# A change to a kernel

A Trainium2 kernel in raw Bass. Each change is traced through the code before it is run; then its result is given, and at the end why.

## The inputs

From the reference program:

~~~python
D_MODEL = 1024
BATCH = 1
SEQ = 256
DEPTH = 2
HEAD_DIM = 128
QBLOCK = 128
A_HEADS = 4
A_KV_RANK = 256
IDX_HEADS = 4
IDX_DIM = 64
DSA_TOPK = 256
B_HEADS = 4
CMP_LEN = 32
CMP_STRIDE = 16
SEL_BLOCK = 64
N_SEL = 8
WINDOW = 512
C_HEADS = 8
NUM_BUCKETS = 32
MAX_DISTANCE = 128
D_FF = 2816
N_EXPERTS = 8
TOP_K = 2
EXPERT_FF = 3584
RMS_EPS = 1e-6
NEG_BIG = -1e30
N_EVEN = (DEPTH + 1) // 2
N_ODD = DEPTH // 2
EVEN_SPLITS = (A_HEADS * HEAD_DIM, A_KV_RANK, IDX_HEADS * IDX_DIM, IDX_DIM, IDX_HEADS,
               B_HEADS * HEAD_DIM, 6 * HEAD_DIM, 3 * B_HEADS)
EVEN_IN = sum(EVEN_SPLITS)
MIX_EVEN = (A_HEADS + B_HEADS) * HEAD_DIM
MIX_ODD = C_HEADS * HEAD_DIM
kernel_name = 'hybrid_dsa_nsa_stickbreak_moe'
_drawn_inputs = setup_inputs
def setup_inputs(seed: int = 0) -> dict:
    key = jax.random.key(seed)
    ks = jax.random.split(key, 32)
    f32 = jnp.float32
    def nrm(k, shape, scale):
        return jax.random.normal(k, shape, f32) * scale
    def gain(k, shape):
        return 1.0 + 0.02 * jax.random.normal(k, shape, f32)
    hd = HEAD_DIM
    return {
        'x': nrm(ks[0], (BATCH, SEQ, D_MODEL), 1.0),
        'rel_bias': nrm(ks[1], (NUM_BUCKETS, A_HEADS + B_HEADS), 0.2),
        'ev_norm_mix': gain(ks[2], (N_EVEN, D_MODEL)),
        'ev_w_in': nrm(ks[3], (N_EVEN, D_MODEL, EVEN_IN), D_MODEL ** -0.5),
        'ev_kv_norm': gain(ks[4], (N_EVEN, A_KV_RANK)),
        'ev_w_uk': nrm(ks[5], (N_EVEN, A_KV_RANK, hd), A_KV_RANK ** -0.5),
        'ev_w_uv': nrm(ks[6], (N_EVEN, A_KV_RANK, hd), A_KV_RANK ** -0.5),
        'ev_cmp_pos': nrm(ks[7], (N_EVEN, 2, CMP_LEN, hd), 0.02),
        'ev_cmp_w1': nrm(ks[8], (N_EVEN, 2, CMP_LEN * hd, hd), (CMP_LEN * hd) ** -0.5),
        'ev_cmp_w2': nrm(ks[9], (N_EVEN, 2, hd, hd), hd ** -0.5),
        'ev_w_out': nrm(ks[10], (N_EVEN, MIX_EVEN, D_MODEL), MIX_EVEN ** -0.5),
        'ev_norm_ffn': gain(ks[11], (N_EVEN, D_MODEL)),
        'ev_w_gate': nrm(ks[12], (N_EVEN, D_MODEL, D_FF), D_MODEL ** -0.5),
        'ev_w_up': nrm(ks[13], (N_EVEN, D_MODEL, D_FF), D_MODEL ** -0.5),
        'ev_w_down': nrm(ks[14], (N_EVEN, D_FF, D_MODEL), D_FF ** -0.5),
        'od_norm_mix': gain(ks[15], (N_ODD, D_MODEL)),
        'od_w_qkv': nrm(ks[16], (N_ODD, D_MODEL, 3 * MIX_ODD), D_MODEL ** -0.5),
        'od_w_out': nrm(ks[17], (N_ODD, MIX_ODD, D_MODEL), MIX_ODD ** -0.5),
        'od_norm_ffn': gain(ks[18], (N_ODD, D_MODEL)),
        'od_w_router': nrm(ks[19], (N_ODD, D_MODEL, N_EXPERTS), D_MODEL ** -0.5),
        'od_w_gate': nrm(ks[20], (N_ODD, N_EXPERTS, D_MODEL, EXPERT_FF), D_MODEL ** -0.5),
        'od_w_up': nrm(ks[21], (N_ODD, N_EXPERTS, D_MODEL, EXPERT_FF), D_MODEL ** -0.5),
        'od_w_down': nrm(ks[22], (N_ODD, N_EXPERTS, EXPERT_FF, D_MODEL), EXPERT_FF ** -0.5),
        'final_norm': gain(ks[23], (D_MODEL,)),
    }
def setup_inputs(seed=0):
    import zlib
    import numpy as np
    out = dict(_drawn_inputs(seed))
    spreads = {}
    factors = {'ev_kv_norm': 8.0,
     'ev_cmp_pos': 4.459,
     'od_norm_ffn': 2.718,
     'final_norm': 8.401,
     'od_norm_mix': 3.641}
    for name, (base, spread) in spreads.items():
        noise = np.random.default_rng([zlib.crc32(name.encode()), seed]).standard_normal(out[name].shape)
        drawn = base * np.exp(spread * noise) if base else spread * noise
        out[name] = __import__('jax').numpy.asarray(drawn.astype(out[name].dtype))
    for name, factor in factors.items():
        out[name] = (out[name] * factor).astype(out[name].dtype)
    return out
~~~

## The kernel

This version passes the check below. Parts that the changes do not touch are left out, as marked.

~~~python
from contextlib import ExitStack
import numpy as np
import concourse.bass as bass
from concourse import mybir
F32 = mybir.dt.float32
F32R = mybir.dt.float32r
ALU = mybir.AluOpType
ACT = mybir.ActivationFunctionType
AX = mybir.AxisListType
P = 128
SEQ = 256
D = 1024
KD = D // P
T = SEQ // P
HD = 128
AH = BH = 4
CH = 8
RANK = 256
IDX_DIM = 64
NB = 32
MAX_DIST = 128
CMP_LEN, CMP_STRIDE = 32, 16
NCMP = (SEQ - CMP_LEN) // CMP_STRIDE + 1
NCP = NCMP + 1
# ... lines 25 to 27 left out
NE = 8
# ... lines 29 to 33 left out
W = 512
# ... lines 35 to 42 left out
UNIT = 2048
R = 6
H = 3
FFN_CHUNKS = [(f, min(W, FF - f)) for f in range(0, FF, W)]
MOE_CHUNKS = [(f, min(W, EFF - f)) for f in range(0, EFF, W)]
def bucket_rows():
    dist = np.arange(SEQ)
    half = NB // 2
# ... lines 51 to 77 left out
def build(nc, x_d, rel_bias, ev_norm_mix, ev_w_in, ev_kv_norm, ev_w_uk, ev_w_uv, ev_cmp_pos, ev_cmp_w1,
          ev_cmp_w2, ev_w_out, ev_norm_ffn, ev_w_gate, ev_w_up, ev_w_down, od_norm_mix, od_w_qkv, od_w_out,
          od_norm_ffn, od_w_router, od_w_gate, od_w_up, od_w_down, final_norm, out_d):
    win = ev_w_in[0].rearrange("(p k) n -> p k n", k=KD)
# ... lines 82 to 89 left out
    U_CMP = len(units)
# ... lines 91 to 93 left out
    U_WO = [0, 0]
    U_WO[0] = len(units)
# ... lines 96 to 114 left out
    U_WO[1] = len(units)
# ... lines 116 to 137 left out
    with ExitStack() as ctx:
        def sb(name, shape, dt=F32):
            return ctx.enter_context(nc.sbuf_tensor(name, shape, dt))
        def sem(name):
            return ctx.enter_context(nc.semaphore(name))
        raw = sb("raw", [P, R, UNIT])
        hi = sb("hi", [P, H, UNIT], F32R)
# ... lines 145 to 151 stand in the diff
        arena_at = nc.sbuf_base
        sb("arena", [P, 2 * KD * SEQ])
        qT = nc.alloc_sbuf_tensor_at("qT", [P, 8, SEQ], F32, offset=arena_at)
        bias_kT = nc.alloc_sbuf_tensor_at("bias_kT", [P, 8, SEQ], F32, offset=arena_at + 4 * KD * SEQ)
        xs_hi = nc.alloc_sbuf_tensor_at("xs_hi", [P, T, D], F32R, offset=arena_at)
        xs_lo = nc.alloc_sbuf_tensor_at("xs_lo", [P, T, D], F32R, offset=arena_at + 4 * KD * SEQ)
# ... lines 158 to 171 stand in the diff
        pos_sb = sb("pos_sb", [CMP_LEN, 2, HD])
        posT = sb("posT", [P, 2, CMP_LEN])
        kv_gain = sb("kv_gain", [P, RANK])
        wr = sb("wr", [P, KD, NE])
        wr_hi = sb("wr_hi", [P, KD, NE], F32R)
        wr_lo = sb("wr_lo", [P, KD, NE], F32R)
# ... lines 178 to 186 stand in the diff
        expsum = sb("expsum", [P, 2, 4])
        inv = sb("inv", [P, 2, 4])
        top8 = sb("top8", [P, 8])
# ... lines 190 to 202 left out
        before = sb("before", [P, P])
        place = sb("place", [P, T, P], F32R)
# ... lines 205 to 208 left out
        ps = ctx.enter_context(nc.psum_tensor("ps", [P, 8, W], F32))
        iqT = kv[:, 0:2 * SEQ].rearrange("p (b s) -> p b s", b=2)
        ikT = kv[:, 2 * SEQ:3 * SEQ]
        akT = kv[:, 3 * SEQ:4 * SEQ]
        skT = kv[:, 4 * SEQ:5 * SEQ]
        wkT = kv[:, 5 * SEQ:6 * SEQ]
# ... lines 215 to 225 stand in the diff
        lo_ready = sem("lo_ready")
        units_used = sem("units_used")
        x_loaded = sem("x_loaded")
        gain_loaded = [sem(f"gain_loaded{i}") for i in range(5)]
        buckets_loaded = sem("buckets_loaded")
        small_loaded = sem("small_loaded")
# ... lines 232 to 243 left out
        bias_flipped = sem("bias_flipped")
        bias_copied = sem("bias_copied")
        bias_masked = sem("bias_masked")
        proj_copied = sem("proj_copied")
# ... lines 248 to 254 left out
        akv_copied = sem("akv_copied")
        idx_done = sem("idx_done")
        idx_relu = sem("idx_relu")
# ... lines 258 to 269 stand in the diff
        logits_ready = sem("logits_ready")
        exps_done = sem("exps_done")
        probs_ready = sem("probs_ready")
# ... lines 273 to 317 left out
        g_hT_ready = sem("g_hT_ready")
        dve_chain = sem("dve_chain")
        act_chain = sem("act_chain")
# ... lines 321 to 329 stand in the diff
        def key_bias(b):
            kind, t = BATCH[b]
            heads = slice(0, AH) if kind == "dsa" else slice(AH, AH + BH)
            if kind == "cmp":
                first = P * (1 - t) + CMP_LEN - 1
                return bias_kT[:, heads, first:first + CMP_STRIDE * (keys(b) - 1) + 1:CMP_STRIDE]
# ... lines 336 to 347 left out
        def unit3(ring, n):
            a, b = shape_of(n)
            return unit(ring, n).rearrange("p (a b) -> p a b", a=a)
# ... lines 351 to 356 left out
        def _(sp):
            for n, (pieces, a, b) in enumerate(units):
                if n >= R:
                    sp.wait_ge(lo_ready, n - R + 1)
                for src, d, cnt in pieces:
                    sp.dma_start(unit3(raw, n)[:, :, d:d + cnt], src).then_inc(raw_landed[n % R], 16)
            with sp.Fori(0, NE) as e:
                for i, (kind, c, q) in enumerate(moe_order):
                    n = U_MOE + i
                    sp.wait_ge(lo_ready, at(n - R + 1, e, PER))
                    if kind == "down":
                        src = moe_down[bass.ds(e, 1), c, :, 2 * q:2 * q + 2, :].rearrange("e p j n -> (e p) j n")
                    else:
                        view = moe_gate if kind == "gate" else moe_up
                        src = view[bass.ds(e, 1), :, 4 * q:4 * q + 4, W * c:W * c + W].rearrange(
                            "e p k f -> (e p) k f")
                    sp.dma_start(unit3(raw, n), src).then_inc(raw_landed[n % R], 16)
            sp.wait_ge(out_ready, T)
            sp.dma_start(out_d[0].rearrange("(t p) d -> p t d", p=P), work[:, 0:T, :]).then_inc(out_stored, 16)
# ... lines 376 to 380 left out
        def _(pool):
            pool.memset(ident[:], 0.0).then_inc(ident_ready, 1)
# ... lines 383 to 396 left out
            pool.dma_start(diag_d, diag_sb[:]).then_inc(diag_stored, 16)
            pool.wait_ge(diag_stored, 16)
            pool.dma_start(hankel, bass.AP(tensor=diag_d.tensor, offset=diag_d.offset,
                                           ap=[[1, P], [SEQ + P, CH], [1, SEQ]])).then_inc(hankel_loaded, 16)
# ... lines 401 to 432 left out
        def _(act):
            chain = [0]
            def link(ins):
                chain[0] += 1
                ins.then_inc(act_chain, 1)
                act.wait_ge(act_chain, chain[0])
# ... lines 439 to 441 left out
            act.dma_start(bucket_sb[:], buckets_d).then_inc(buckets_loaded, 16)
            act.dma_start(pos_sb[:], ev_cmp_pos[0].rearrange("j l d -> l j d")).then_inc(small_loaded, 16)
            act.dma_start(wuk[:], ev_w_uk[0].rearrange("(p k) d -> p k d", k=2)).then_inc(small_loaded, 16)
            act.dma_start(wuv[:], ev_w_uv[0].rearrange("(p k) d -> p k d", k=2)).then_inc(small_loaded, 16)
            act.dma_start(w2[:], ev_cmp_w2[0].rearrange("j p d -> p j d")).then_inc(small_loaded, 16)
            act.dma_start(kv_gain[:], row_to_all(ev_kv_norm[0])).then_inc(small_loaded, 16)
            act.dma_start(wr[:], od_w_router[0].rearrange("(p k) e -> p k e", k=KD)).then_inc(small_loaded, 16)
            act.dma_start(gain[:, 1, :], row_to_all(gains[1])).then_inc(gain_loaded[1], 16)
            done = [0]
            def split(n, e=None):
                act.wait_ge(raw_landed[n % R], at(landed(n), e, 16 * PER // R))
                if n >= H:
                    act.wait_ge(units_used, at(n - H + 1, e, PER))
                act.activation(unit(hi, n), unit(raw, n), ACT.Copy).then_inc(hi_ready, 1)
            def splits_to(n):
                while done[0] < n:
                    split(done[0])
                    done[0] += 1
# ... lines 460 to 473 left out
            act.activation(diag_sb[:], ps[0:CH, 7, 0:SEQ + P], ACT.Copy).then_inc(diag_copied, 1)
            splits_to(H)
            xT_high(0)
            def projected(g, n):
                splits_to(n + 2)
                act.wait_ge(units_used, n)
            projected(0, 2)
            act.activation(iqT, score_psum(0, SEQ)[:, 0:2, :], ACT.Copy).then_inc(proj_copied, 1)
            act.activation(ikT, ps[:, 1, 0:SEQ], ACT.Copy).then_inc(proj_copied, 1)
            projected(1, 4)
            act.activation(qT[:, 0:4, :], score_psum(2, SEQ), ACT.Copy).then_inc(proj_copied, 1)
            for a in range(4):
                act.wait_ge(bias_flipped, a + 1)
                act.activation(bias_kT[:, 2 * a:2 * a + 2, :], ps[:, 4 + a, :].rearrange("p (h s) -> p h s", h=2),
                               ACT.Copy).then_inc(bias_copied, 1)
            projected(2, 6)
            act.activation(tok[:], ps[:, 4:6, :], ACT.Copy).then_inc(proj_copied, 1)
            for i, t in enumerate((1, 0)):
# ... lines 492 to 495 left out
                act.activation(logit_tile(0, n), score_psum(6, n), ACT.Relu, scale=IDX_DIM ** -0.5)\
                    .then_inc(idx_relu, 1)
# ... lines 498 to 501 left out
            act.activation(qT[:, 4:8, :], score_psum(2, SEQ), ACT.Copy).then_inc(proj_copied, 1)
# ... lines 503 to 506 left out
            act.activation(rawT, score_psum(0, SEQ)[:, 0:2, :], ACT.Copy).then_inc(proj_copied, 1)
            act.activation(kv[:, 4 * SEQ:6 * SEQ].rearrange("p (b s) -> p b s", b=2),
                           score_psum(0, SEQ)[:, 2:4, :], ACT.Copy).then_inc(proj_copied, 1)
            act.wait_ge(akv_done, 1)
            act.activation(akT, ps[:, 5, 0:SEQ], ACT.Copy).then_inc(akv_copied, 1)
# ... lines 512 to 526 stand in the diff
                for h in range(4):
                    ins = act.activation(prob_tile(b, n)[:, h, :], logit_tile(b, n)[:, h, :], ACT.Exp,
                                         bias=negmax[:, b % 2, h:h + 1], accum_out=expsum[:, b % 2, h:h + 1])
                ins.then_inc(exps_done, 1)
            def copy_probT(b, n, bank):
                act.wait_ge(probT_done, b + 1)
                if n < P:
                    act.activation(probT[0:n, 0], ps[0:n, bank, :].rearrange("p (h q) -> p h q", h=4),
                                   ACT.Copy).then_inc(probT_copied, 1)
                else:
                    act.activation(probT[:, 0:n // P], ps[:, bank:bank + n // P, :].rearrange("p t (h q) -> p t h q", h=4),
                                   ACT.Copy).then_inc(probT_copied, 1)
            def heads_hi(g, heads, t, bank):
# ... lines 540 to 554 stand in the diff
                total = len(ffn_order(chunks))
                per_c = T * len(chunks)
                def to(n):
                    n = min(n, total)
                    if e is None:
                        splits_to(first + n)
# ... lines 561 to 570 left out
                for c, (g_end, u_end, d_end) in enumerate(ends):
                    w = chunks[c][1]
                    to(g_end + 2)
                    act.wait_ge(units_used, at(first + g_end, e, PER))
# ... lines 575 to 593 left out
            for g in range(6):
                splits_to(U_QKV + 2 * g + 4)
                act.wait_ge(units_used, U_QKV + 2 * g + 2)
                if g < 2:
                    act.activation(qT[:, 4 * g:4 * g + 4, :], score_psum(2 * g, SEQ), ACT.Copy, scale=SCALE)\
                        .then_inc(proj_copied, 1)
                elif g < 4:
                    act.activation(bias_kT[:, 4 * g - 8:4 * g - 4, :], score_psum(2 * g, SEQ), ACT.Copy)\
                        .then_inc(proj_copied, 1)
                else:
                    act.activation(v1[:, :, W * (g - 4):W * (g - 4) + W], ps[:, 2 * g - 8:2 * g - 6, :], ACT.Copy)\
                        .then_inc(proj_copied, 1)
            splits_to(U_WO[1] + H)
            def sigmoids(b):
# ... lines 608 to 612 left out
                act.activation(logit_tile(b, n), zt, ACT.Sigmoid, scale=-1.0).then_inc(rest_ready, 1)
# ... lines 614 to 616 left out
            for b in range(NSTICK):
# ... lines 618 to 621 left out
                act.wait_ge(pv_done, NBATCH + b + 1)
# ... lines 623 to 625 left out
            act.activation(wr_hi[:], wr[:], ACT.Copy).then_inc(wr_hi_ready, 1)
            xT_high(3)
            act.activation(xs_hi[:], work[:, 0:T, :], ACT.Copy).then_inc(xs_hi_ready, 1)
            for t in range(T):
                act.wait_ge(router_max, t + 1)
                act.activation(rexp[:, t], rlog[:, t, 0:NE], ACT.Exp, bias=rneg[:, t:t + 1]).then_inc(router_exp, 1)
            def gathered_high(e=None):
                for b in range(2):
                    act.wait_ge(gathered, at(b + 1 if e is None else b + 3, e, 2))
                    act.activation(xg_hi[:, 4 * b:4 * b + 4, :], ps[:, 2 + b, :].rearrange("p (k s) -> p k s", k=4),
                                   ACT.Copy).then_inc(xg_hi_ready, 1)
            def y_high(e=None):
                act.wait_ge(units_used, at(U_MOE if e is not None else U_MOE + NE * PER, e, PER))
                act.activation(y_hi, ps[:, 0:2, :].rearrange("p a n -> p (a n)"), ACT.Copy).then_inc(y_hi_ready, 1)
            fits = few(act)
            with act.If(fits):
                gathered_high()
                with act.Fori(0, NE) as e:
# ... lines 644 to 650 left out
                    for c, (g_end, u_end, d_end) in enumerate(GB):
                        to(g_end + 2)
                        act.wait_ge(units_used, at(U_MOE + g_end, e, PER))
                        if c:
                            act.wait_ge(g_h_done, at(c, e, NC))
                        act.activation(work[:, 0, 0:W], ps[:, 4 + 2 * c % 3, :], ACT.Silu).then_inc(g_silu_done, 1)
                        to(u_end + 2)
                        if c == 2:
                            act.wait_ge(placeT_done, at(1, e, 1))
                            act.activation(placeT[:], ps[:, 2, 0:SEQ], ACT.Copy).then_inc(placeT_ready, 1)
# ... lines 661 to 672 left out
        def _(dve):
            chain = [0]
            def link(ins):
                chain[0] += 1
                ins.then_inc(dve_chain, 1)
                dve.wait_ge(dve_chain, chain[0])
# ... lines 679 to 683 left out
            def splits_to(n):
                while done[0] < n:
                    split(done[0])
                    done[0] += 1
# ... lines 688 to 696 left out
            def norm(i, vcount):
                rms(i, lambda t: x[:, t, :], D, 0, vcount)
                dve.wait_ge(gain_loaded[i], 16)
                for t in range(T):
                    dve.scalar_tensor_tensor(out=work[:, t, :], in0=x[:, t, :], scalar=stat[:, 2 + t:3 + t],
                                             in1=gain[:, i % 2, :], op0=ALU.mult, op1=ALU.mult)\
                        .then_inc(xs_ready if i < 4 else out_ready, 1)
            def xT_low(i):
                for b in range(4):
                    dve.wait_ge(xT_hi_ready, 4 * i + b + 1)
                    dst = xT_lo[:, 2 * b:2 * b + 2, :]
# ... lines 708 to 713 stand in the diff
            splits_to(2)
            xT_low(0)
            splits_to(4)
# ... lines 717 to 722 stand in the diff
            for t in range(T):
                link(dve.tensor_tensor_reduce(work[:, 1, RANK * t:RANK * t + RANK], tok[:, t, 0:RANK],
                                              tok[:, t, 0:RANK], 1.0, 0.0, ALU.mult, ALU.add, stat[:, 4 + t:5 + t]))
            dve.tensor_scalar(stat[:, 4:6], stat[:, 4:6], 1.0 / RANK, EPS, ALU.mult, ALU.add).then_inc(var_ready, 1)
            def index_sum(i, t):
                n = P * (t + 1)
                dve.wait_ge(idx_relu, i + 1)
# ... lines 730 to 738 left out
            def top_keys(i, t):
                n = P * (t + 1)
                dve.wait_ge(idx_masked, i + 1)
                src = iscore[:, t, 0:n]
                for r in range(TOPK // 8):
                    link(dve.max(top8[:], src))
                    link(dve.match_replace(topw[:, 0:n], top8[:], src, TAKEN))
                    src = topw[:, 0:n]
                link(dve.tensor_tensor(iscore[:, t, 0:n], topw[:, 0:n], iscore[:, t, 0:n], ALU.is_equal))
# ... lines 748 to 750 left out
            link(dve.reciprocal(stat[:, 6:8], stat[:, 6:8]))
            dve.wait_ge(small_loaded, 16 * 6)
            for t in range(T):
# ... lines 754 to 791 stand in the diff
                dve.wait_ge(scores_done, b + 1)
                lt = logit_tile(b, n)
                link(dve.scalar_tensor_tensor(out=lt, in0=score_psum(2 * (b % 2), n), scalar=SCALE, in1=key_bias(b),
                                              op0=ALU.mult, op1=ALU.add))
                if kind == "dsa":
# ... lines 797 to 811 left out
            def heads_lo(i, heads, t, bank):
                dve.wait_ge(oT_hi_ready, i + 1)
                dve.tensor_tensor(xT_lo[:, heads, P * t:P * t + P], ps[:, bank, :].rearrange("p (h q) -> p h q", h=4),
                                  xT_hi[:, heads, P * t:P * t + P].bitcast(F32), ALU.subtract).then_inc(oT_ready, 1)
            dve.wait_ge(bias_masked, 1)
# ... lines 817 to 831 stand in the diff
                    dve.wait_ge(units_used, U_WO[layer] + 2 * n + 2)
                    for t in range(T):
                        xs = x[:, t, W * n:W * n + W]
                        link(dve.tensor_tensor(xs, xs, ps[:, 2 * n + t, :], ALU.add))
            add_out(0)
            splits_to(U_FFN + H - 1)
            norm(1, 3)
            xT_low(1)
            def ffn(chunks, first, e=None, cbase=0):
# ... lines 841 to 858 left out
                for c, (g_end, u_end, d_end) in enumerate(ends):
# ... lines 860 to 864 left out
                    dve.wait_ge(units_used, at(first + u_end, e, PER))
                    for t in range(T):
# ... lines 867 to 870 left out
                        dve.tensor_tensor(work[:, 1, W * t:W * t + w], work[:, 0, W * t:W * t + w],
                                          ps[:, 4 + (4 * c + 2 + t) % 3, 0:w], ALU.mult).then_inc(h_done, 1)
# ... lines 873 to 876 left out
                dve.wait_ge(units_used, at(first + total, e, PER))
# ... lines 878 to 895 left out
            def sticks(b):
                t, g = STICK[b]
                n = P * (t + 1)
                if b >= 2:
                    dve.wait_ge(probT_done, NBATCH + b - 1)
# ... lines 901 to 908 left out
                dve.tensor_tensor(pt, beta, pt, ALU.mult).then_inc(sticks_done, 1)
# ... lines 910 to 962 left out
            def add_scattered(i, e=None):
                first = 0 if e is not None else 4 * NE
# ... lines 965 to 976 left out
            with dve.If(fits):
                make_place()
                gathered_low()
                with dve.Fori(0, NE) as e:
# ... lines 981 to 987 left out
                    for c, (g_end, u_end, d_end) in enumerate(GB):
# ... lines 989 to 1007 left out
                        dve.tensor_tensor(hT_lo[:, :, 0:P], ps[:, 7, :].rearrange("p (j q) -> p j q", q=P),
                                          hT_hi[:, :, 0:P].bitcast(F32), ALU.subtract).then_inc(g_hT_ready, 1)
# ... lines 1010 to 1021 left out
        def _(pe):
            used = [0]
            def take(n, e=None):
                pe.wait_ge(lo_ready, at(n + 1, e, PER))
            def three(out, s_hi, s_lo, m_hi, m_lo, start, stop):
                pe.matmul(out, s_hi, m_hi, start=start, stop=False, skip_group_check=True)
                pe.matmul(out, s_hi, m_lo, start=False, stop=False, skip_group_check=True)
                return pe.matmul(out, s_lo, m_hi, start=False, stop=stop, skip_group_check=True)
            def project_T(first, blocks, bank, extra=None):
                for q in range(2):
                    n = first + q
                    take(n)
                    wh, wl = unit3(hi, n), unit3(lo, n)
# ... lines 1035 to 1048 left out
                    ins.then_inc(units_used, 1)
            def project(first, banks):
                for q in range(2):
                    n = first + q
                    take(n)
                    wh, wl = unit3(hi, n), unit3(lo, n)
# ... lines 1055 to 1059 left out
                    ins.then_inc(units_used, 1)
            def transpose_x(i):
                pe.wait_ge(xs_ready, 2 * i + 2)
                for b in range(4):
                    for k in range(2):
                        for t in range(T):
                            o = k * SEQ + t * P
                            ins = pe.transpose(ps[:, b, o:o + P], work[:, t, 2 * b + k::KD], ident[:])
                    ins.then_inc(xT_done, 1)
                pe.wait_ge(xT_ready, 4 * i + 4)
            pe.wait_ge(buckets_loaded, 32)
            pe.matmul(ps[0:CH, 7, 0:SEQ + P], rel_sb[:], bucket_sb[:], start=True, stop=True).then_inc(diag_done, 1)
# ... lines 1072 to 1081 stand in the diff
                                    start=True, stop=True)
                ins.then_inc(bias_flipped, 1)
            pe.wait_ge(bias_copied, 4)
            project(4, (4, 5))
            pe.wait_ge(proj_copied, 2)
            for i, t in enumerate((1, 0)):
                n = P * (t + 1)
                if i:
                    pe.wait_ge(idx_relu, i)
# ... lines 1091 to 1096 left out
            pe.wait_ge(proj_copied, 3)
# ... lines 1098 to 1106 left out
            pe.wait_ge(small_loaded, 16 * 6)
            for k in range(2):
                pe.matmul(ps[:, 5, 0:SEQ], wuk[:, k, :], latT[:, k, :], start=(k == 0), stop=(k == 1))
            for t in range(T):
                for k in range(2):
# ... lines 1112 to 1141 stand in the diff
                if b >= 2:
                    pe.wait_ge(logits_ready, b - 1)
                kT = {"dsa": akT, "sel": skT, "win": wkT, "cmp": ckT}[kind]
                out = score_psum(2 * (b % 2), n)
                for h in range(4):
                    hq = h if kind == "dsa" else AH + h
                    ins = pe.matmul(out[:, h, :], qT[:, hq, P * t:P * t + P], kT[:, 0:n], start=True, stop=True)
                ins.then_inc(scores_done, 1)
            def transpose_probs(b, b_tile, n, bank):
                for c in range(max(n // P, 1)):
                    m = min(n, P)
                    for h in range(4):
                        ins = pe.transpose(ps[0:m, bank + c, P * h:P * h + P], prob_tile(b_tile, n)[:, h, P * c:P * c + m],
                                           ident[:])
# ... lines 1156 to 1161 stand in the diff
                pe.wait_ge(probs_ready, b + 1)
# ... lines 1163 to 1169 stand in the diff
                for c in range(max(n // P, 1)):
                    m = min(n, P)
# ... lines 1172 to 1180 stand in the diff
                    project(U_WO[layer] + 2 * n, (2 * n, 2 * n + 1))
            project_out(0)
            transpose_x(1)
            def ffn(chunks, first, e=None, cbase=0):
# ... lines 1185 to 1187 left out
                def bank_free(c, i):
# ... lines 1189 to 1191 left out
                    pc, pi = gi // 4, gi % 4
                    pe.wait_ge(silu_done if pi < 2 else h_done, at(T * (cbase + pc) + pi % 2 + 1, e, per_c))
                def gate_or_up(c, base, i0, start_n):
                    w = chunks[c][1]
                    nk = UNIT // w
                    for q in range(cu[c][0]):
                        n = first + start_n + q
                        take(n, e)
                        wh, wl = unit3(hi, n), unit3(lo, n)
# ... lines 1201 to 1209 left out
                        ins.then_inc(units_used, 1)
# ... lines 1211 to 1220 left out
                def down(c, start_n):
                    w = chunks[c][1]
                    pe.wait_ge(hT_ready, at(T * (cbase + c) + T, e, per_c))
                    for q in range(cu[c][1]):
                        n = first + start_n + q
                        take(n, e)
                        wh, wl = unit3(hi, n), unit3(lo, n)
# ... lines 1228 to 1236 left out
                        ins.then_inc(units_used, 1)
# ... lines 1238 to 1253 left out
            pe.wait_ge(proj_copied, 9)
            project(U_QKV + 8, (0, 1))
            project(U_QKV + 10, (2, 3))
            def stick_scores(b):
                t, g = STICK[b]
                n = P * (t + 1)
                if b == 0:
                    pe.wait_ge(proj_copied, 11)
# ... lines 1262 to 1270 left out
            for b in range(NSTICK):
# ... lines 1272 to 1285 left out
                for h in range(4):
                    hd = 4 * g + h
                    for c in range(n // P):
                        ins = pe.matmul(ps[:, 2 + b % 2, P * h:P * h + P], v1[:, c, HD * hd:HD * hd + HD],
                                        probT[:, c, h, :], start=(h == 0 and c == 0), stop=(h == 3),
                                        skip_group_check=True)
# ... lines 1292 to 1323 left out
            def scatter(i, e=None):
                first = 0 if e is not None else 4 * NE
# ... lines 1326 to 1335 left out
            with pe.If(fits):
                gather()
                with pe.Fori(0, NE) as e:
                    def columns(c, base, which):
# ... lines 1340 to 1343 left out
                        for q in range(2):
                            n = U_MOE + base + q
                            take(n, e)
                            wh, wl = unit3(hi, n), unit3(lo, n)
# ... lines 1348 to 1352 left out
                    def rows(c, base):
                        pe.wait_ge(g_hT_ready, at(c + 1, e, NC))
                        for q in range(2):
                            n = U_MOE + base + q
                            take(n, e)
                            wh, wl = unit3(hi, n), unit3(lo, n)
# ... lines 1359 to 1408 left out
~~~

## The check

Each version is built for the chip and then run in the instruction-level simulator with its race detector on. The run must end, and the outputs must be finite and agree with the reference within bounds. A version can fail by a data race, a semaphore race, a deadlock, NaN or inf, wrong values, a read of memory that it has not written, or a refusal by the build. The simulator fills memory that was never written with NaN and refuses most reads of bytes that still belong to an earlier tile.

## Change 1, to the kernel above

~~~diff
--- before.py
+++ after.py
@@ -145,7 +145,10 @@
         lo = sb("lo", [P, H, UNIT], F32R)
         x = sb("x", [P, T, D])
         work = sb("work", [P, 4, D])
+        probT_at = nc.sbuf_base
         probT = sb("probT", [P, T, 4, P])
+        bucket_sb = nc.alloc_sbuf_tensor_at("bucket_sb", [NB, SEQ + P], F32, offset=probT_at)
+        diag_sb = nc.alloc_sbuf_tensor_at("diag_sb", [CH, SEQ + P], F32, offset=probT_at + 4 * (SEQ + P))
         xT_hi = sb("xT_hi", [P, KD, SEQ], F32R)
         xT_lo = sb("xT_lo", [P, KD, SEQ], F32R)
         gain = sb("gain", [P, 2, D])
@@ -158,14 +161,15 @@
         kv = sb("kv", [P, 9 * SEQ])
         tok = sb("tok", [P, T, W])
         latT = sb("latT", [P, T, SEQ])
+        hT_at = nc.sbuf_base
         hT_hi = sb("hT_hi", [P, 4, SEQ], F32R)
         hT_lo = sb("hT_lo", [P, 4, SEQ], F32R)
+        blk_tail = sb("blk_tail", [P, P])
+        blk = nc.alloc_sbuf_tensor_at("blk", [P, 4 * CMP_LEN * NCP + P], F32R, offset=hT_at)
         iscore = sb("iscore", [P, T, SEQ])
         ident = sb("ident", [P, P])
         flip = sb("flip", [P, P])
-        bucket_sb = sb("bucket_sb", [NB, SEQ + P])
         rel_sb = sb("rel_sb", [NB, CH])
-        diag_sb = sb("diag_sb", [CH, SEQ + P])
         wuk = sb("wuk", [P, 2, HD])
         wuv = sb("wuv", [P, 2, HD])
         w2 = sb("w2", [P, 2, HD])
@@ -178,9 +182,8 @@
         small = sb("small", [P, T, 16])
         gates = sb("gates", [P, T, 12])
         stat = sb("stat", [P, 8])
-        hid = sb("hid", [P, 2, NCP])
-        hid2 = sb("hid2", [P, 2, NCP])
-        hid3 = sb("hid3", [P, 2, NCP])
+        hid = sb("hid", [NCP, 2 * HD])
+        hidT = sb("hidT", [P, 2, NCP])
         ckT = sb("ckT", [P, NCP])
         cv = sb("cv", [NCP, HD])
         negmax = sb("negmax", [P, 2, 4])
@@ -215,11 +218,16 @@
         av = kv[:, 6 * SEQ:7 * SEQ].rearrange("p (t d) -> p t d", t=T)
         rawT = kv[:, 7 * SEQ:9 * SEQ].rearrange("p (j s) -> p j s", j=2)
         v1 = kv[:, 0:T * D].rearrange("p (t d) -> p t d", t=T)
-        blk_hi, blk_lo = (h[:].rearrange("p j s -> p (j s)").rearrange("p (j l n) -> p j l n", j=2, n=NCP)
-                          for h in (hT_hi, hT_lo))
+        hid2, hid3 = latT[0:NCP, 0, :], latT[0:NCP, 1, :]
+        def blk_part(part, j):
+            first = (2 * part + j) * CMP_LEN * NCP
+            return blk[:, first:first + CMP_LEN * NCP]
+        def blk_window(part, j, place):
+            first = ((2 * part + j) * CMP_LEN + place) * NCP
+            return blk[:, first:first + P]
         xg_hi, xg_lo = (h[:, 0:4, :].rearrange("p a (b s) -> p (a b) s", s=P) for h in (xT_hi, xT_lo))
         y_hi, y_lo = (h[:, 4:8, :].rearrange("p a s -> p (a s)") for h in (xT_hi, xT_lo))
-        topw = work[:, 3, 0:SEQ]
+        topw = rawT[:, 0, :]
         hankel = work[:, 2:4, :].rearrange("p a (b s) -> p (a b) s", s=SEQ)
         raw_landed = [sem(f"raw_landed{i}") for i in range(R)]
         hi_ready = sem("hi_ready")
@@ -258,12 +266,15 @@
         idx_summed = sem("idx_summed")
         idx_masked = sem("idx_masked")
         pos_done = sem("pos_done")
+        pos_copied = sem("pos_copied")
         blk_made = sem("blk_made")
         blk_hi_ready = sem("blk_hi_ready")
         blk_ready = sem("blk_ready")
         gelu_arg = sem("gelu_arg")
         gelu_exp = sem("gelu_exp")
         hid_ready = sem("hid_ready")
+        hidT_done = sem("hidT_done")
+        hidT_copied = sem("hidT_copied")
         ckv_done = sem("ckv_done")
         ckv_copied = sem("ckv_copied")
         scores_done = sem("scores_done")
@@ -321,9 +332,13 @@
         out_ready = sem("out_ready")
         out_stored = sem("out_stored")
         block = ctx.enter_context(nc.Block())
-        BATCH = [("dsa", 0), ("dsa", 1), ("sel", 0), ("win", 0), ("cmp", 0), ("sel", 1), ("win", 1), ("cmp", 1)]
-        GROUP = [0, 1, 2, 2, 2, 3, 3, 3]
+        BATCH = [("dsa", 0), ("sel", 0), ("win", 0), ("dsa", 1), ("sel", 1), ("win", 1), ("cmp", 0), ("cmp", 1)]
+        GROUP = [0, 2, 2, 1, 3, 3, 2, 3]
         NBATCH = len(BATCH)
+        def opens(b):
+            return GROUP[b] not in GROUP[:b]
+        def closes(b):
+            return GROUP[b] not in GROUP[b + 1:]
         def keys(b):
             kind, t = BATCH[b]
             return P * (t + 1) if kind != "cmp" else (NCMP - CMP_STRIDE // 2 if t == 0 else NCMP)
@@ -512,15 +527,8 @@
             act.activation(av, ps[:, 5, SEQ:W].rearrange("p (t d) -> p t d", t=T), ACT.Copy).then_inc(akv_copied, 1)
             for j in range(2):
                 act.wait_ge(blk_made, j + 1)
-                act.activation(blk_hi[:, j], work[:, 1, W * j:W * j + W].rearrange("p (l n) -> p l n", n=NCP),
-                               ACT.Copy).then_inc(blk_hi_ready, 1)
-            splits_to(U_WO[0])
-            act.wait_ge(gelu_arg, 1)
-            act.activation(hid3[:], hid2[:], ACT.Exp, scale=-2.0 * (2.0 / np.pi) ** 0.5).then_inc(gelu_exp, 1)
-            act.wait_ge(ckv_done, 1)
-            act.activation(ckT[:, 0:NCMP], ps[:, 4, 0:NCMP], ACT.Copy).then_inc(ckv_copied, 1)
-            act.activation(cv[0:NCMP, :], ps[0:NCMP, 5, 0:HD], ACT.Copy).then_inc(ckv_copied, 1)
-            splits_to(U_WO[0] + H)
+                act.activation(blk_part(0, j), work[:, 1, W * j:W * j + W], ACT.Copy).then_inc(blk_hi_ready, 1)
+            splits_to(U_CMP + 3)
             def exps(b):
                 act.wait_ge(logits_ready, b + 1)
                 n = keys(b)
@@ -540,15 +548,30 @@
                 act.activation(xT_hi[:, heads, P * t:P * t + P], ps[:, bank, :].rearrange("p (h q) -> p h q", h=4),
                                ACT.Copy).then_inc(oT_hi_ready, 1)
             exps(0)
+            splits_to(U_CMP + 4)
             exps(1)
+            splits_to(U_CMP + 5)
             for b in range(NBATCH):
                 copy_probT(b, keys(b), 4)
-                g = GROUP[b]
-                if b + 1 == NBATCH or GROUP[b + 1] != g:
+                if b == 3:
+                    act.wait_ge(ckv_done, 1)
+                    act.activation(ckT[:, 0:NCMP], ps[:, 7, 0:NCMP], ACT.Copy).then_inc(ckv_copied, 1)
+                    act.activation(cv[0:NCMP, :], ps[0:NCMP, 7, HD:2 * HD], ACT.Copy).then_inc(ckv_copied, 1)
+                if closes(b):
+                    g = GROUP[b]
                     act.wait_ge(pv_done, b + 1)
                     heads_hi(g, slice(4 * (g // 2), 4 * (g // 2) + 4), g % 2, 6 + g % 2)
                 if b + 2 < NBATCH:
                     exps(b + 2)
+                if b < 2:
+                    splits_to(U_CMP + 6 + b)
+                if b == 1:
+                    act.wait_ge(gelu_arg, 1)
+                    act.activation(hid3, hid2, ACT.Exp, scale=-2.0 * (2.0 / np.pi) ** 0.5).then_inc(gelu_exp, 1)
+                if b == 2:
+                    act.wait_ge(hidT_done, 1)
+                    act.activation(hidT[:], ps[:, 7, 2 * HD:2 * HD + 2 * NCP].rearrange("p (j n) -> p j n", j=2),
+                                   ACT.Copy).then_inc(hidT_copied, 1)
             splits_to(U_FFN + H - 1)
             def ffn(chunks, first, e=None, cbase=0):
                 pos, ends = [0], bounds(chunks)
@@ -708,6 +731,7 @@
                     dve.tensor_tensor(dst, ps[:, b, :].rearrange("p (k s) -> p k s", k=2),
                                       xT_hi[:, 2 * b:2 * b + 2, :].bitcast(F32), ALU.subtract).then_inc(xT_ready, 1)
             dve.memset(root[:], 1.0)
+            dve.memset(blk_tail[:], 0.0)
             dve.memset(ones[:], 1.0).then_inc(ones_ready, 1)
             dve.wait_ge(x_loaded, 16)
             norm(0, 1)
@@ -717,6 +741,8 @@
             dve.wait_ge(proj_copied, 2)
             link(dve.tensor_copy(small[:], ps[:, 1, SEQ:SEQ + 32].rearrange("p (t n) -> p t n", t=T)))
             dve.tensor_scalar(small[:, :, 0:4], small[:, :, 0:4], 0.5, None, ALU.mult).then_inc(small_copied, 1)
+            dve.wait_ge(pos_done, 1)
+            dve.tensor_copy(posT[:], ps[:, 6, 0:2 * CMP_LEN].rearrange("p (j l) -> p j l", j=2)).then_inc(pos_copied, 1)
             splits_to(8)
             dve.wait_ge(proj_copied, 4)
             dve.wait_ge(xT_done, 4)
@@ -754,38 +780,35 @@
                 dve.scalar_tensor_tensor(out=tok[:, t, 0:RANK], in0=tok[:, t, 0:RANK], scalar=stat[:, 6 + t:7 + t],
                                          in1=kv_gain[:], op0=ALU.mult, op1=ALU.mult).then_inc(lat_ready, 1)
             splits_to(10)
-            dve.wait_ge(bias_flipped, 4)
-            top_keys(0, 1)
-            splits_to(12)
-            top_keys(1, 0)
-            dve.wait_ge(pos_done, 1)
-            link(dve.tensor_copy(posT[:], ps[:, 7, 0:2 * CMP_LEN].rearrange("p (j l) -> p j l", j=2)))
-            dve.wait_ge(proj_copied, 7)
+            dve.wait_ge(pos_copied, 1)
+            dve.wait_ge(proj_copied, 6)
             half = CMP_STRIDE
             for j in range(2):
-                blk = work[:, 1, W * j:W * j + W].rearrange("p (l n) -> p l n", n=NCP)
+                both = work[:, 1, W * j:W * j + W].rearrange("p (l n) -> p l n", n=NCP)
                 src = rawT[:, j, :].rearrange("p (n l) -> p l n", l=half)
-                dve.memset(blk[:, :, NCMP:NCP], 0.0)
+                dve.memset(both[:, :, NCMP:NCP], 0.0)
                 for a in range(2):
-                    ins = dve.tensor_tensor(blk[:, half * a:half * a + half, 0:NCMP], src[:, :, a:a + NCMP],
+                    ins = dve.tensor_tensor(both[:, half * a:half * a + half, 0:NCMP], src[:, :, a:a + NCMP],
                                             posT[:, j, half * a:half * a + half].unsqueeze(2)
                                             .broadcast_to([P, half, NCMP]), ALU.add)
                 ins.then_inc(blk_made, 1)
             for j in range(2):
                 dve.wait_ge(blk_hi_ready, j + 1)
-                dve.tensor_tensor(blk_lo[:, j], work[:, 1, W * j:W * j + W].rearrange("p (l n) -> p l n", n=NCP),
-                                  blk_hi[:, j].bitcast(F32), ALU.subtract).then_inc(blk_ready, 1)
-            splits_to(U_WO[0])
-            dve.wait_ge(units_used, U_WO[0])
-            link(dve.tensor_copy(hid[:], ps[:, 7, 64:64 + 2 * NCP].rearrange("p (j n) -> p j n", j=2)))
-            link(dve.tensor_tensor(hid2[:], hid[:], hid[:], ALU.mult))
-            link(dve.tensor_scalar(hid2[:], hid2[:], 0.044715, 1.0, ALU.mult, ALU.add))
-            dve.tensor_tensor(hid2[:], hid2[:], hid[:], ALU.mult).then_inc(gelu_arg, 1)
-            dve.wait_ge(gelu_exp, 1)
-            link(dve.tensor_scalar(hid3[:], hid3[:], 1.0, None, ALU.add))
-            link(dve.reciprocal(hid3[:], hid3[:]))
-            dve.tensor_tensor(hid[:], hid[:], hid3[:], ALU.mult).then_inc(hid_ready, 1)
-            splits_to(U_WO[0] + H)
+                dve.tensor_tensor(blk_part(1, j), work[:, 1, W * j:W * j + W], blk_part(0, j).bitcast(F32),
+                                  ALU.subtract).then_inc(blk_ready, 1)
+            splits_to(U_CMP + 3)
+            dve.wait_ge(blk_made, 2)
+            top_keys(1, 0)
+            def gelu():
+                dve.wait_ge(units_used, U_CMP + 4)
+                link(dve.tensor_copy(hid[:], ps[0:NCP, 7, 0:2 * HD]))
+                link(dve.tensor_tensor(hid2, hid[:], hid[:], ALU.mult))
+                link(dve.tensor_scalar(hid2, hid2, 0.044715, 1.0, ALU.mult, ALU.add))
+                dve.tensor_tensor(hid2, hid2, hid[:], ALU.mult).then_inc(gelu_arg, 1)
+                dve.wait_ge(gelu_exp, 1)
+                link(dve.tensor_scalar(hid3, hid3, 1.0, None, ALU.add))
+                link(dve.reciprocal(hid3, hid3))
+                dve.tensor_tensor(hid[:], hid[:], hid3, ALU.mult).then_inc(hid_ready, 1)
             def logits(b):
                 kind, t = BATCH[b]
                 n = keys(b)
@@ -817,15 +840,22 @@
             dve.wait_ge(gates_masked, 1)
             logits(0)
             logits(1)
+            splits_to(U_CMP + 4)
             normalise(0)
+            top_keys(0, 1)
+            splits_to(U_CMP + 5)
             for b in range(NBATCH):
                 if b + 1 < NBATCH:
                     normalise(b + 1)
                 if b + 2 < NBATCH:
                     logits(b + 2)
                 g = GROUP[b]
-                if b + 1 == NBATCH or GROUP[b + 1] != g:
+                if closes(b):
                     heads_lo(g, slice(4 * (g // 2), 4 * (g // 2) + 4), g % 2, 6 + g % 2)
+                if b < 2:
+                    splits_to(U_CMP + 6 + b)
+                if b == 1:
+                    gelu()
             def add_out(layer):
                 for n in range(2):
                     splits_to(min(U_WO[layer] + 2 * n + 4, U_MOE))
@@ -1072,10 +1102,16 @@
             pe.wait_ge(ident_ready, 2)
             transpose_x(0)
             project_T(0, 3, 0, (384, 16))
+            pe.wait_ge(small_loaded, 16 * 6)
+            for j in range(2):
+                ins = pe.transpose(ps[:, 6, CMP_LEN * j:CMP_LEN * j + CMP_LEN], pos_sb[:, j, :],
+                                   ident[0:CMP_LEN, 0:CMP_LEN])
+            ins.then_inc(pos_done, 1)
             project_T(2, 4, 2)
             pe.wait_ge(hankel_loaded, 16)
             pe.wait_ge(flip_ready, 2)
             pe.wait_ge(diag_copied, 1)
+            pe.wait_ge(pos_copied, 1)
             for a in range(4):
                 for h in range(2):
                     ins = pe.matmul(ps[:, 4 + a, SEQ * h:SEQ * h + SEQ], flip[:], hankel[:, 2 * a + h, :],
@@ -1112,30 +1148,32 @@
                     ins = pe.matmul(ps[:, 5, SEQ + HD * t:SEQ + HD * t + HD], latT[:, k, P * t:P * t + P], wuv[:, k, :],
                                     start=(k == 0), stop=(k == 1))
             ins.then_inc(akv_done, 1)
-            pe.wait_ge(small_loaded, 16 * 6)
-            pe.wait_ge(idx_relu, 2)
-            for j in range(2):
-                ins = pe.transpose(ps[:, 7, CMP_LEN * j:CMP_LEN * j + CMP_LEN], pos_sb[:, j, :],
-                                   ident[0:CMP_LEN, 0:CMP_LEN])
-            ins.then_inc(pos_done, 1)
-            for j in range(2):
-                pe.wait_ge(blk_ready, j + 1)
-                for q in range(2):
-                    n = U_CMP + 2 * j + q
-                    take(n)
-                    wh, wl = unit3(hi, n), unit3(lo, n)
-                    for l in range(16):
-                        ins = three(ps[:, 7, 64 + NCP * j:64 + NCP * j + NCP], wh[:, l, :], wl[:, l, :],
-                                    blk_hi[:, j, 16 * q + l, :], blk_lo[:, j, 16 * q + l, :],
-                                    q == 0 and l == 0 and j == 0, q == 1 and l == 15)
-                    ins.then_inc(units_used, 1)
-            pe.wait_ge(hid_ready, 1)
             pe.wait_ge(akv_copied, 2)
-            pe.matmul(ps[:, 4, 0:NCMP], w2[:, 0, :], hid[:, 0, 0:NCMP], start=True, stop=True)
-            pe.matmul(ps[0:NCMP, 5, 0:HD], hid[:, 1, 0:NCMP], w2[:, 1, :], start=True, stop=True)\
-                .then_inc(ckv_done, 1)
-            pe.wait_ge(ckv_copied, 2)
             pe.wait_ge(proj_copied, 7)
+            def compress(i):
+                if i == 0:
+                    pe.wait_ge(blk_ready, 2)
+                    pe.wait_ge(idx_relu, 2)
+                j, q = i // 2, i % 2
+                take(U_CMP + i)
+                wh, wl = unit3(hi, U_CMP + i), unit3(lo, U_CMP + i)
+                for l in range(16):
+                    place = 16 * q + l
+                    ins = three(ps[:, 7, HD * j:HD * j + HD], blk_window(0, j, place), blk_window(1, j, place),
+                                wh[:, l, :], wl[:, l, :], i == 0 and l == 0, q == 1 and l == 15)
+                ins.then_inc(units_used, 1)
+            def transpose_hidden():
+                pe.wait_ge(hid_ready, 1)
+                for j in range(2):
+                    first = 2 * HD + NCP * j
+                    ins = pe.transpose(ps[:, 7, first:first + NCP], hid[:, HD * j:HD * j + HD], ident[0:NCP, 0:NCP])
+                ins.then_inc(hidT_done, 1)
+            def compressed():
+                pe.wait_ge(hidT_copied, 1)
+                pe.matmul(ps[:, 7, 0:NCMP], w2[:, 0, :], hidT[:, 0, 0:NCMP], start=True, stop=True)
+                pe.matmul(ps[0:NCMP, 7, HD:2 * HD], hidT[:, 1, 0:NCMP], w2[:, 1, :], start=True, stop=True)\
+                    .then_inc(ckv_done, 1)
+                pe.wait_ge(ckv_copied, 2)
             def scores(b):
                 kind, t = BATCH[b]
                 n = keys(b)
@@ -1156,6 +1194,8 @@
                 ins.then_inc(probT_done, 1)
             scores(0)
             scores(1)
+            compress(0)
+            compress(1)
             for b in range(NBATCH):
                 kind, t = BATCH[b]
                 n, g = keys(b), GROUP[b]
@@ -1163,7 +1203,9 @@
                 transpose_probs(b, b, n, 4)
                 if b + 2 < NBATCH:
                     scores(b + 2)
-                first = b == 0 or GROUP[b - 1] != g
+                first = opens(b)
+                if b == 3:
+                    compressed()
                 if first and g >= 2:
                     pe.wait_ge(oT_ready, g - 1)
                 pe.wait_ge(probT_copied, b + 1)
@@ -1172,9 +1214,12 @@
                     val = {"dsa": av[:, c, :], "sel": tok[:, c, RANK:RANK + HD],
                            "win": tok[:, c, RANK + HD:W], "cmp": cv[0:min(m, NCMP), :]}[kind]
                     ins = pe.matmul(ps[:, 6 + g % 2, :], val, probT[0:m, c].rearrange("p h q -> p (h q)"),
-                                    start=(first and c == 0), stop=(b + 1 == NBATCH or GROUP[b + 1] != g),
-                                    skip_group_check=True)
+                                    start=(first and c == 0), stop=closes(b), skip_group_check=True)
                 ins.then_inc(pv_done, 1)
+                if b < 2:
+                    compress(b + 2)
+                if b == 2:
+                    transpose_hidden()
             def project_out(layer):
                 pe.wait_ge(oT_ready, 4 * layer + 4)
                 for n in range(2):
~~~

### Trace

1. The hunks, in order.
- Allocation: `bucket_sb` and `diag_sb` move onto `probT`. `blk` is laid over `hT_hi`, `hT_lo` and a new `blk_tail`. `hid` becomes [NCP, 2*HD], `hidT` is new, and `hid2`/`hid3` become `latT` rows.
- Views: `blk_part`, `blk_window`; `topw` moves from `work[:, 3]` to `rawT[:, 0]`.
- Semaphores: `pos_copied`, `hidT_done`, `hidT_copied`.
- Order: new `BATCH` and `GROUP`, with `opens` and `closes`.
- ACT: one flat copy per j into `blk_part(0, j)`; unit splits, the gelu Exp and the hidden copies spread over the batch loop.
- DVE: `blk_tail` memset; early `posT` copy from bank 6; `top_keys(0, 1)` and `gelu` moved.
- PE: early position transposes into bank 6; `compress`, `transpose_hidden`, `compressed` in bank 7, mixed with the batches.

2. Overlaid bytes. `probT` has 2·4·128·4 = 4096 bytes per partition; `bucket_sb` takes 0–1535 and `diag_sb` 1536–3071. PE reads `bucket_sb` before `diag_done`; Pool waits `diag_stored` before loading `hankel`, and PE waits `hankel_loaded`. The first `probT` write follows `probT_done` 1, which PE raises later. Closed. `blk` needs (4·32·16+128)·4 = 8704 bytes; `hT_hi` + `hT_lo` + `blk_tail` give 4096+4096+512 = 8704. They are allocated in succession with nothing between, as for the arena. FFN writes to `hT_hi` come long after the last `compress`. Memory use falls: 3072 bytes of separate tensors go, while `hid` and `blk_tail` add about 1.5 KiB.

3. Does any window read unwritten bytes? The last is part 1, j 1, place 31: first = (3·32+31)·16 = 2032, end 2160 < 2176. Columns 2048–2159 lie in `blk_tail`, zeroed by `dve.memset(blk_tail[:], 0.0)` before later DVE increments that PE waits on. Earlier windows spill into later places, j or part; `compress(0)` waits `blk_ready` 2, so all four parts are written. The memset is fp32 while the read is F32R through another name. Zero needs no rounding; whether the builder checks producers by address, the Trainium skill does not say. This remains a small H risk.

4. Shapes and values. Stationary is [128, 128], moving `wh[:, l, :]` is [128, 128], output `ps[:, 7, HD*j:HD*j+HD]`. Rows 0–15 are windows n at place l; rows 16–127 hold finite sums that nobody reads. `three` gives hi·hi + hi·lo + lo·hi with the roles swapped correctly. `blk_part` is flat (l n) like `work[:, 1]`, with W = 32·16.

5. Accumulation bits. `start` is set only at i = 0, l = 0. The Trainium skill's PSUM page says that this clears the whole bank over the written quadrants, so j = 1 overwrites columns 128–255 at its first matmul. Does anything start in bank 7 between i = 0 and i = 3? b = 0 uses group 0, bank 6; b = 1 uses group 2, bank 6. None does. Group 2 in bank 6 opens at b = 1, continues at b = 2 and closes at b = 6; no other group starts there meanwhile. Group 1 uses bank 7 at b = 3 only, after `compressed()`; group 3 runs b = 4, 5, 7.

6. Bank conflicts. The index scores used banks 6–7, and `compress(0)` waits `idx_relu` 2. `gelu` reads bank 7 after `units_used` U_CMP+4, and PE's next bank 7 write waits `hid_ready`. ACT's `hidT` copy is followed by `hidT_copied`, the `ckT`/`cv` copies by `ckv_copied` 2. Group 2 waits `oT_ready` 1, group 3 waits `oT_ready` 2; closings come at b = 0, 3, 6, 7 as groups 0, 1, 2, 3, so `oT_hi_ready` i+1 matches. The position transposes use bank 6, and `pos_copied` stands before the flips into banks 4–7. Scores 0 and 1 write banks 0–3 after `proj_copied` 7; probability transposes use banks 4–5 after `akv_copied` 2.

7. Deadlock through units, with U_CMP = C. Unit C+2 on ACT waits `units_used` C, reached by the projections. PE runs `scores(0)`, `scores(1)`, `compress(0)`, `compress(1)`: lo units C and C+1 are ready from `splits_to(U_CMP + 3)`, so `units_used` reaches C+2. ACT's unit C+3 waits C+1 and unit C+4 waits C+2: both reached. At b = 0, `compress(2)` needs lo of C+2, present; ACT's unit C+5 waits C+3, raised there. At b = 1, `compress(3)` uses unit C+3; unit C+6 waits C+4, raised there.

8. Deadlock through the hidden chain. At b = 1, DVE does `normalise(2)` (ACT's `exps(2)` came at b = 0), `logits(3)` (PE's `scores(3)` came earlier in b = 1), then `gelu`. ACT finishes `exps(3)` and C+6 before waiting `gelu_arg`; DVE, once it has raised that, waits for that Exp. PE at b = 2 needs probs 3 (done), ACT's copy 3 (after the Exp), then `hid_ready`. ACT at b = 2 does `exps(4)` first: `logits(4)` needs `scores(4)`, issued before `transpose_hidden`. At b = 3, PE issues transposes, `scores(5)`, then `compressed`; ACT's copy 4 needs `probT_done` 4, already raised, then it serves `ckv_done`. No cycle. `scores(6)`, the first use of `ckT`, comes at b = 4, after `ckv_copied` 2.

9. Removed waits. `dve.wait_ge(bias_flipped, 4)` guarded `work[:, 3]` against `hankel`; `topw` no longer lies there. The new `topw` overwrites `rawT` after `blk_made` 2, so its readers are done. Could `exps` hit `hankel`? ACT itself waited every `bias_flipped` earlier. `top_keys(1, 0)` precedes `logits(0)`, which is dsa t = 0; `top_keys(0, 1)` precedes the loop, and dsa t = 1 is `logits(3)` at b = 1. `proj_copied` 6 suffices for `rawT`, ACT's sixth counted copy. `posT` is guarded by `pos_copied`.

10. `latT` rows as `hid2`/`hid3`. PE's last `latT` read is the akv group, before `compress(3)` on the same in-order queue, and `gelu` waits that unit. All operands sit on partitions 0–15, so the vector page's two-quadrant hazard does not arise. RAW pairs on DVE pass through `link`, `gelu_exp` or another engine. `hid` is [16, 256]; each transpose gives [128, 16] into columns 256–287; `hidT[:, j, 0:15]` then matches `w2`.

11. The bodies of `logit_tile`, `prob_tile`, `normalise` and Pool's masking are left out; printed uses are keyed by b, kind and t, which fits the reordering.

12. Weighing: no fault found. The riskiest new access is the 128-column window reaching other parts and the tail, closed by `pe.wait_ge(blk_ready, 2)` and the `blk_tail` memset. The residue is the F32R producer question and the unseen lines. The forecast is a pass.

Verdict before the run: it passes the check (chance of passing: 83 in 100).

### Result

The version read memory that it had not written, or went out of bounds.

~~~text
RuntimeError: Attempt to read data for sbuf tensor blk_55 (id: 28) accessed memory that's potentially conflicting with
  - blk_tail (line 140, 
~~~

## Trying a fix

The message refuses a read of `blk` (tensor `blk_55`, id 28) on bytes held by `blk_tail`; line 140, the `return` in `sb`, belongs to `blk_tail`. The text is cut there, so any further tensor is unseen. `blk` has 2176 columns, and its last 128, 2048 to 2175, are `blk_tail`. Those columns are written only by `dve.memset(blk_tail[:], 0.0)`, which change 1 added. For part 1, j 1, place 25, `blk_window` starts at (96+25)·16 = 1936 and ends at 2064, so `compress(3)` reads the tail at places 25 to 31. The bytes hold zero but belong to the other name. The repair here writes them through `blk`. A subtraction of `x` from itself does so with an F32R output, as `blk_part(1, j)` is written. `bucket_sb` and `diag_sb` are written and read under their own names.

~~~diff
--- before.py
+++ after.py
@@ -732,7 +732,8 @@
                                       xT_hi[:, 2 * b:2 * b + 2, :].bitcast(F32), ALU.subtract).then_inc(xT_ready, 1)
             dve.memset(root[:], 1.0)
-            dve.memset(blk_tail[:], 0.0)
             dve.memset(ones[:], 1.0).then_inc(ones_ready, 1)
             dve.wait_ge(x_loaded, 16)
+            dve.tensor_tensor(blk[:, 4 * CMP_LEN * NCP:4 * CMP_LEN * NCP + P], x[:, 0, 0:P], x[:, 0, 0:P],
+                              ALU.subtract)
             norm(0, 1)
             splits_to(2)
~~~

The tail is now written and read as `blk`, while `blk_tail` only reserves the space. The inputs are finite, so the difference is zero; `x_loaded` precedes it, and the later `blk_ready` increments on the same engine cover it for PE. No semaphore count or allocation changes. The remaining risk is a fault hidden behind `compress(3)`, in the gelu chain, the bank 7 transposes or the reordered batches, whose bodies are partly left out. Chance of passing: 77 in 100.

The patched version passed the check.

The run confirms that the read is accepted once the tail is written through `blk`, and that no second fault showed; the patched version was not run on a chip. It does not test the subtraction apart from the change of name. The bytes still hold zero and reach the same windows, so the patch quiets the check while the outputs stay as they were. It gives up only the tail's independence from `x_loaded` and from finite values in `x`.

## Why change 1 failed

The check refuses most reads of bytes that belong to another tensor, this one among them, and here they belong to the tensor that last wrote them, whatever their values. Before the change, `blk_hi` and `blk_lo` were views of `hT_hi` and `hT_lo`, read as written. On a chip the failing version would read the same zeros, ordered before `blk_ready`, into output rows that nobody uses, so by the code only the checker objects (not run).

The trace in hindsight. Step 3 went wrong. It found the right bytes, columns 2048 to 2159 in `blk_tail`, and noted that the read goes "through another name", then closed on the zeros being there. It treated the question as one of F32R producers for the builder, a small H risk, and assumed that a write under `blk_tail` counts for a read under `blk`. The check stated that most reads of bytes belonging to an earlier tile are refused. Step 12 then named this very window as the riskiest access and closed it with the memset under the other name.

Step 2 checked the space of `blk` by byte sums and did not ask under which name its tail is written; its sums, 8704 on both sides, are right. The trace named no second fault, and the patched version showed none.

To carry over. When a raw Bass change lays one tensor over others with `alloc_sbuf_tensor_at`, list for every read range, padding included, the tensor name under which it was last written; this simulator refuses most reads through a name whose bytes were last written under another.
